# A change to a kernel

A Trainium2 kernel in raw Bass. Each change is traced through the code before it is run; then its result is given, and at the end why.

## The inputs

From the reference program:

~~~python
D_MODEL = 1024
BATCH = 1
SEQ = 256
DEPTH = 2
CHUNK = 64
HEAD_DIM = 64
ROT_DIM = HEAD_DIM // 4
ROPE_THETA = 500000.0
N_HEADS_A = 6
N_HEADS_B = 5
N_HEADS_C = 5
WIDTH_A = N_HEADS_A * HEAD_DIM
WIDTH_B = N_HEADS_B * HEAD_DIM
WIDTH_C = N_HEADS_C * HEAD_DIM
MIX_WIDTH = WIDTH_A + WIDTH_B + WIDTH_C
IDX_HEADS = 8
IDX_DIM = 64
TOPK_MAX = 256
PREV_CHUNKS = 8
BAND = (PREV_CHUNKS + 1) * CHUNK
REL_CLIP = 128
Q_BLOCK = 128
N_BRANCH = 3
FFN_HIDDEN = -(-8 * D_MODEL // (3 * 256)) * 256
RMS_EPS = 1e-6
FORGET_BIAS_LO = 2.0
FORGET_BIAS_HI = 6.0
SPLIT_SIZES = (WIDTH_A, WIDTH_A, WIDTH_A, IDX_HEADS * IDX_DIM, IDX_DIM, IDX_HEADS,
               3 * WIDTH_B, 3 * WIDTH_C, N_HEADS_C, N_BRANCH * D_MODEL)
IN_WIDTH = sum(SPLIT_SIZES)
N_MIXERS = 2
MOBA_HEADS = 16
MOBA_BLOCK = 256
MOBA_TOPK = 3
MOBA_Q_CHUNK = 32
DIL_GROUPS = ((128, 1), (512, 4), (2048, 16))
DIL_HEADS_PER_GROUP = 4
DIL_HEADS = DIL_HEADS_PER_GROUP * len(DIL_GROUPS)
DIL_BLOCK = 128
def setup_inputs(seed=0):
    out = dict(first_inputs(seed))
    for name, value in second_inputs(seed + 1).items():
        if name != "x":
            out[name + "_2"] = value
    return out
def setup_inputs(seed=0):
    import zlib
    import numpy as np
    out = dict(_drawn_inputs(seed))
    spreads = {}
    factors = {'ada_b': 3.32, 'norm1_g': 3.155}
    for name, (base, spread) in spreads.items():
        noise = np.random.default_rng([zlib.crc32(name.encode()), seed]).standard_normal(out[name].shape)
        drawn = base * np.exp(spread * noise) if base else spread * noise
        out[name] = __import__('jax').numpy.asarray(drawn.astype(out[name].dtype))
    for name, factor in factors.items():
        out[name] = (out[name] * factor).astype(out[name].dtype)
    return out
~~~

## The kernel

This version passes the check below. Parts that the changes do not touch are left out, as marked.

~~~python
from contextlib import ExitStack
import numpy as np
import concourse.bass as bass
from concourse import mybir
F32 = mybir.dt.float32
F32R = mybir.dt.float32r
I32 = mybir.dt.int32
ALU = mybir.AluOpType
ACT = mybir.ActivationFunctionType
AX_X = mybir.AxisListType.X
P = 128
S = 256
NT = S // P
D = 1024
KT = D // P
CW = 512
DEPTH = 2
DH = 64
# ... lines 19 to 21 left out
DFF = 4096
# ... lines 23 to 26 left out
ALPHA = (2.0 * DEPTH) ** 0.25
# ... lines 28 to 86 left out
    at, cols = {}, 0
    for name, a in parts:
        at[name] = (cols, cols + a.shape[1])
# ... lines 90 to 93 left out
        self.sem, self.name, self.known, self.new = sem, name, book[0], book[1]
        self.count = 0
    def mark(self, event):
        self.count += 1
        self.new[self.name, event] = self.count
        return 1
    def at(self, event):
        return self.known[self.name, event] if self.known else 1
# ... lines 102 to 104 left out
    pair = [0]
    def chunk(key, src, row0, ktiles, col0, ncols, steps=None):
# ... lines 107 to 111 left out
            u["tiles"] = [[(k0 + i, i)] for i in range(n)] if steps is None else steps[k0 // UNIT_K]
# ... lines 113 to 116 left out
    def vec(name, src, col0, ncols=CW):
# ... lines 118 to 125 left out
        return dict(key=("ada", l, c), kind="ada", units=units)
# ... lines 127 to 186 left out
        late = [ada(l, 8), ada(l, 9)] if l == 0 else []
# ... lines 188 to 191 left out
        for cc in range(D // CW):
# ... lines 193 to 197 left out
        for cc in range(D // CW):
# ... lines 199 to 217 left out
        for cc in range(1 if l + 1 < DEPTH else 0, D // CW):
# ... lines 219 to 221 left out
        heads = (MOBA_H, DIL_H)[i]
# ... lines 223 to 226 left out
        for cc in range(2):
# ... lines 228 to 231 left out
        for cc in range(2):
# ... lines 233 to 236 left out
    for kind in ("ada", "w"):
        for n, u in enumerate(u for u in stream if u["kind"] == kind):
            u["index"] = n
    last = {}
# ... lines 241 to 243 left out
        last[place] = c["key"]
# ... lines 245 to 253 left out
    kind = "MD"[i]
# ... lines 255 to 258 left out
def program(nc, ctx, dram, out, cat, book):
    chunks, stream = plan()
    by_key = {c["key"]: c for c in chunks}
# ... lines 262 to 285 left out
    X, _ = place("x_rows", [P, NT, D])
    O, _ = place("o_rows", [P, NT, D])
    HT, _ = place("turned", [P, KT + 1, 2, S], F32R)
    RAW, _ = place("raw_units", [P, NR, UNIT_K, CW])
    HI_, _ = place("hi_units", [P, NH, UNIT_K, CW], F32R)
    LO, _ = place("lo_units", [P, NH, UNIT_K, CW], F32R)
    VEC, _ = place("row_vectors", [P, NV, CW])
    PROJ, union = place("proj_rows", [P, NT, PROJ_W])
    GATES, gates_at = place("gate_rows", [P, NT, 3 * D])
    ADA_G, _ = place("ada_units", [P, NG, UNIT_K, CW], at=gates_at)
    AT, _ = place("turned_wide", [P, DFF // P, 2, S], F32R, at=union)
    TG, _ = place("ffn_tanh", [P, 2, NT, CW], at=union + FFN // P * 2 * S * 4)
    RT, _ = place("mlp_relu", [P, 2, NT, CW], at=union + DFF // P * 2 * S * 4)
    one_end = union + max(FFN // P * 2 * S * 4 + 2 * NT * CW * 4, NT * (PROJ_W + 3 * D) * 4)
    MOD, mod_at = place("mod_rows", [P, 6 * D], at=-(-one_end // 64) * 64)
    free_at = [mod_at]
    def in_mod(name, shape):
        t, at = place(name, shape, at=free_at[0])
# ... lines 304 to 306 left out
    QKT = in_mod("qk_turned", [P, 2, 2 * S])
# ... lines 308 to 311 left out
    QKV, _ = place("qkv_rows", [P, NT, 3 * D], at=union)
    RTMP, _ = place("rotary_tmp", [P, 2, CW], at=union + DFF // P * 2 * S * 4)
# ... lines 314 to 317 left out
    SM, _ = place("scores", [P, 3, 3 * P])
    PT, pt_at = place("probs_turned", [P, 2, 3 * P])
    MB, _ = place("bias_masks", [P, HB, S])
    CM, cm_at = place("forget_masks", [P, HC, 3 * P])
    ADA_M, _ = place("ada_units_2", [P, NC, UNIT_K, CW], at=pt_at)
    assert pt_at + NC * UNIT_K * CW * 4 <= cm_at + HC * 3 * P * 4
    n_const = cat["eps"][1]
    CON, _ = place("constants", [P, n_const])
    DILM, _ = place("dilated_masks", [P, 3, S], at=cm_at)
    SMALL, _ = place("small", [P, 420])
    SQ = SM[:, :, :].rearrange("p a b -> p (a b)")[:, 0:NT * CW].rearrange("p (t n) -> p t n", t=NT)
    POS, _ = place("positions_int", [P, NT], I32)
    RB, _ = place("rel_rows", [DEPTH * HB, 2 * REL + 1], at=cm_at)
    RE, _ = place("rel_extended", [DEPTH * HB, 3 * P], at=cm_at + 2048)
    assert max(top) <= nc.sbuf_usable_end, (max(top), nc.sbuf_usable_end)
    scratch = nc.dram_tensor("rel_scratch", [DEPTH * HB, 3 * P], F32)
    def con(name):
        a, b = cat[name]
        return CON[:, a:b]
# ... lines 337 to 345 left out
    MX, NM, RS, RR = (small(48) for _ in range(4))
    STAT = small(24)
    MV, RSTD, NMR = small(4), small(2), small(2)
# ... lines 349 to 355 stand in the diff
    N_SM = 3
    GATE_STEP = 2
    def sem(name):
# ... lines 359 to 371 left out
    vec_used = signal("vec_used")
    product = signal("product")
    drained = signal("drained")
# ... lines 375 to 377 left out
    rows = signal("rows")
    act_side = signal("act_side")
# ... lines 380 to 383 left out
    exped = signal("exped")
    p_in_psum = signal("p_in_psum")
    p_turned = signal("p_turned")
    p_turned_act = signal("p_turned_act")
    headed = signal("headed")
    head_out = signal("head_out")
    forget = signal("forget")
    chain = signal("chain")
# ... lines 392 to 407 left out
        if what in ("norm1_g", "norm2_g"):
            return drained, ("ada", ix[0], ix[1] + (2 if what == "norm1_g" else 8))
        if what in ("ada_b", "b_in", "b_gate"):
# ... lines 411 to 414 left out
    def _(sp):
# ... lines 416 to 418 left out
        for item in stream:
            if item["kind"] == "vec":
                n = item["index"]
                if n >= NV:
                    signal_, event = freed_by(vectors[n - NV])
# ... lines 424 to 434 left out
            if item["kind"] == "ada":
# ... lines 436 to 438 left out
                    sp.wait_ge(drained.sem, drained.at(("ffo", 0, 1)))
# ... lines 440 to 443 left out
                src = dram["ada_w"][l].rearrange("(p k) n -> p k n", p=P)[:, i * UNIT_K:(i + 1) * UNIT_K, c * CW:(c + 1) * CW]
                sp.dma_start(ada_raw(item), src).then_inc(ada_in[item["home"]][item["slot"]], 16)
            else:
                src, row0, n, col0, ncols = item["src"]
# ... lines 448 to 458 left out
                sp.wait_ge(vec_used.sem, vec_used.at(("ln_mlp_b", 1, 1)))
# ... lines 460 to 462 left out
    def _(pool):
        for u in (i for i in ring if i["kind"] == "w"):
            s, n, w = u["index"] % NH, u["n"], u["ncols"]
            pool.wait_ge(hi_ready.sem, hi_ready.at(u["index"]))
            for b in range(n):
                pool.tensor_tensor(LO[:, s, b, 0:w], RAW[:, u["slot"], b, 0:w], HI_[:, s, b, 0:w].bitcast(F32),
                                   ALU.subtract).then_inc(lo_ready.sem, lo_ready.mark((u["index"], b)))
    @block.tensor
# ... lines 471 to 481 stand in the diff
            s, w = u["index"] % NH, u["ncols"]
# ... lines 483 to 488 stand in the diff
                    passes = ((0, HI_), (0, LO), (1, HI_))
                    for q, (part, W) in enumerate(passes):
                        ins = pe.matmul(BANK[2 * c["pair"] + t][:, 0:w], xs[:, part, :], W[:, s, b, 0:w],
                                        start=(i == 0 and m == 0 and q == 0),
                                        stop=(i == len(c["units"]) - 1 and m == len(nt) - 1 and q == 2))
            if tiles[-1] == NT - 1:
# ... lines 495 to 508 stand in the diff
                pe.wait_ge(turned_lo.sem, turned_lo.at((tag, "tile", n - 2)))
            signal_, event = ready(t, half)
            pe.wait_ge(signal_.sem, signal_.at(event))
            for j in range(4):
                ins = pe.transpose(BANK[(TQ, TP)[n % 2]][:, j * P:(j + 1) * P],
                                   src[:, t, (4 * half + j) * P:(4 * half + j + 1) * P], con("ident"))
            ins.then_inc(turned.sem, turned.mark((tag, "tile", n)))
# ... lines 516 to 523 stand in the diff
                if i >= 2:
                    turn_tile(tag, src, i, ready)
            for i in range(SPLIT):
                pe.wait_ge(turned_lo.sem, turned_lo.at((tag, "tile", 2 + i // 2)))
                unit(c, i, A, (1,))
# ... lines 529 to 534 left out
                      start=True, stop=True).then_inc(product.sem, product.mark(c["key"]))
        def gemms(A, n=None, until=None):
# ... lines 537 to 543 left out
        def turn(tag, src, groups, n, ready, ntiles=KT):
# ... lines 545 to 547 left out
            signal_, event = ready(g)
# ... lines 549 to 557 left out
        def turn_and_start(tag, src, ready, A, ntiles=KT, turned_before=0, between=None):
            n_groups = -(-ntiles // 2)
            c = todo.pop(0)
            for n in range(n_groups + 1):
                if between and n == 2:
                    ada_sum(between)
                if turned_before <= n < n_groups:
                    turn(tag, src, range(n_groups), n, ready, ntiles)
# ... lines 566 to 572 stand in the diff
            for i in range(len(c["units"])):
                if i == 2 * last - 2:
                    turn_ffn(pe, turned, turned_lo, rows, drained, tag, last, width, BANK, TQ, TP, O, con)
# ... lines 576 to 584 stand in the diff
                    pe.wait_ge(qk_turned.sem, qk_turned.at((tag, h // 2)))
                    last = h + 1 - 2 * len(pipe["sb"])
                    if last >= 0:
                        by = exped if heads[last]["kind"] == "I" else masked
                        pe.wait_ge(by.sem, by.at((tag, last)))
                    if h == 0 and heads[0]["kind"] == "I":
                        pe.wait_ge(drained.sem, drained.at(("ada", tag, (7, 9)[tag])))
# ... lines 592 to 596 left out
                    for n in range(2):
                        rows_ = slice(n * DH, (n + 1) * DH)
                        pe.matmul(score_bank(pipe, h + n)[:, S:S + P], pipe["qk"][rows_, slot, 0:P], kk[rows_, 0:P], start=True, stop=True)\
                            .then_inc(scored.sem, scored.mark((tag, h + n)))
                if k < len(heads) and k % 2 == 0:
# ... lines 602 to 605 left out
                    with_k = one["kind"] != "I" or one["h"] == 0
                    for what, at in (("q", 0), ("k", S))[:2 if with_k else 1]:
                        for t in range(NT):
# ... lines 609 to 644 stand in the diff
            def weave(k, l=l):
                if 3 <= k < 3 + HC + 1:
                    forget_products(l, k - 3)
                if k >= GATE_STEP and todo[0]["key"][0:2] == ("gate", l):
                    c = todo[0]
                    unit(c, (k - GATE_STEP) % 4, HT)
                    if (k - GATE_STEP) % 4 == 3:
                        todo.pop(0)
# ... lines 653 to 659 left out
                        .then_inc(forget.sem, forget.mark((l, "cols")))
# ... lines 661 to 673 left out
            ready = lambda g: (head_out, (l, kinds[g]))
# ... lines 675 to 685 left out
            ready = lambda g: (drained, ("branch", l, g // 2, "A"))
            turn(("y", l), O, range(4), 0, ready)
            turn(("y", l), O, range(4), 1, ready)
            branch(1, "B")
# ... lines 690 to 697 stand in the diff
                    for what in ("ffg", "ffu"):
                        if (what, j) != ("ffg", 0):
                            c = todo.pop(0)
                            assert c["key"] == (what, l, j)
                            for i in range(len(c["units"])):
                                unit(c, i, HT)
# ... lines 704 to 732 stand in the diff
        c = by_key[key]
        if c["kind"] == "ada":
            e.wait_ge(product.sem, product.at(key))
# ... lines 736 to 741 stand in the diff
        else:
            e.wait_ge(unit_used.sem, unit_used.at(last_unit[key]))
        return BANK[2 * by_key[key]["pair"] + t]
    @block.scalar
    def _(act):
# ... lines 747 to 758 left out
        def prep_chunk(key, ahead=NH):
            prep(last_unit[key] + 1 + ahead)
        def turn_hi(tag, A, ntiles=KT, order=None, part=slice(None)):
            for m, g in list(enumerate(order or range(-(-ntiles // 2))))[part]:
                n = min(2, ntiles - 2 * g)
                act.wait_ge(turned.sem, turned.at((tag, g)))
                act.activation(A[:, 2 * g:2 * g + n, 0, :], BANK[(TQ, TP)[m % 2]][:, 0:n * S].rearrange("p (k s) -> p k s", k=n),
                               ACT.Copy).then_inc(turned_hi.sem, turned_hi.mark((tag, g)))
        def turn_hi_ffn(tag, j, n):
            for t in range(NT):
                act.wait_ge(turned.sem, turned.at((tag, j, t)))
                act.activation(AT[:, 4 * j:4 * j + n, 0, t * P:(t + 1) * P], BANK[(TQ, TP)[t]][:, 0:n * P].rearrange("p (k s) -> p k s", k=n),
                               ACT.Copy).then_inc(turned_hi.sem, turned_hi.mark((tag, j, t)))
        def turn_hi_tile(tag, A, n):
            t, half = n // 2, n % 2
            act.wait_ge(turned.sem, turned.at((tag, "tile", n)))
# ... lines 775 to 787 stand in the diff
            act.activation(NMR[:, 0:1], con("eps")[:, 0:1], ACT.Sqrt).then_inc(act_chain.sem, act_chain.mark(("table", tag)))
        def root(tag, dst, src, eps, scale):
            act.wait_ge(rows.sem, rows.at(("var", tag)))
            act.activation(dst, src, ACT.Sqrt, scale=scale, bias=con("eps")[:, eps:eps + 1])\
                .then_inc(act_side.sem, act_side.mark(("root", tag)))
        def across_norm(key, tag, rms, next_tag):
            m = min(SPLIT, len(by_key[key]["units"]))
            upto = last_unit[key] + 1 + NH - m
            prep(upto)
# ... lines 797 to 804 stand in the diff
                    prep(upto + min(m, 2 * t + half + 1))
                    if next_tag is not None:
                        turn_hi_tile(next_tag, HT, 2 * t + half)
        def attention(tag, heads, weave, pipe):
            for k in range(len(heads) + (pipe["turn"] if pipe["act_copies"] else pipe["score"])):
                weave(k)
                if k < len(heads) and k % 2 == 0:
                    hd, p = heads[k], k // 2
                    bank = BANK[TQ]
# ... lines 814 to 816 left out
                        act.wait_ge(scored.sem, scored.at((tag, 2 * (p - pipe["n_qk"]) + 1)))
# ... lines 818 to 844 left out
                        act.wait_ge(headed.sem, headed.at((tag, h - pipe["n_pt"])))
# ... lines 846 to 856 left out
        for what, dst in (("sin", SIN), ("cos", COS)):
# ... lines 858 to 862 left out
        for half in range(2):
# ... lines 864 to 867 left out
        for l in range(DEPTH):
# ... lines 869 to 880 left out
            first = by_key[("gate", l, 0)]["units"][0]["index"]
# ... lines 882 to 885 left out
            def weave(k, l=l):
                if k == 1:
                    act.wait_ge(rows.sem, rows.at(("nabs", l)))
                    act.activation(ZE, ZA, ACT.Exp).then_inc(act_side.sem, act_side.mark(("ze", l)))
                if k == 2:
                    act.wait_ge(rows.sem, rows.at(("zu", l)))
                    act.activation(ZL, ZU, ACT.Ln).then_inc(act_side.sem, act_side.mark(("zl", l)))
                prep(first + min(max(k - GATE_STEP, 0) + 1, 4 * N_GATE) + 3)
                if k >= 6 + GATE_STEP and (k - 6 - GATE_STEP) % 4 == 0:
                    gate_tanh((k - 6 - GATE_STEP) // 4)
# ... lines 896 to 909 left out
            n_ff = -(-FFN // CW)
            for j in range(n_ff):
                n = min(CW, FFN - j * CW)
                prep_chunk(("ffg", l, j))
                banks = product_ready(act, ("ffg", l, j))
                for t in range(NT):
                    if j >= 2:
                        act.wait_ge(drained.sem, drained.at(("ffu", l, j - 2)))
                    ins = act.activation(TG[:, j % 2, t, 0:n], banks[t][:, 0:n], ACT.Tanh, scale=0.5)
                ins.then_inc(act_side.sem, act_side.mark(("tg", l, j)))
                if j:
                    turn_hi_ffn(("a", l), j - 1, CW // P)
                prep_chunk(("ffu", l, j))
            first = by_key[("ffo", l, 0)]["units"][0]["index"]
            prep(first + 2 * n_ff - 4 + NH)
# ... lines 925 to 931 stand in the diff
            for j in range(-(-3 * len(heads) * DH // CW)):
                prep_chunk(("qkv", i, j))
            attention(("two", i), heads, lambda k: None, TWO)
            if i == 1:
                act.wait_ge(rows.sem, rows.at("group_max"))
                act.activation(MX[:, 0:3 * 4 * NT], NM[:, 0:3 * 4 * NT], ACT.Exp, scale=-1.0)\
                    .then_inc(act_side.sem, act_side.mark("group_exp"))
# ... lines 939 to 941 left out
            for j in range(DFF // CW):
                prep_chunk(("mi", i, j))
                banks = product_ready(act, ("mi", i, j))
                if j >= 2:
                    act.wait_ge(rows.sem, rows.at(("a2", i, j - 2)))
# ... lines 947 to 951 left out
            first = by_key[("mo", i, 0)]["units"][0]["index"]
# ... lines 953 to 957 left out
    def _(dve):
        v = nc.vector
        step = [0]
        def link(ins):
            step[0] += 1
            ins.then_inc(chain.sem, chain.mark(step[0]))
            dve.wait_ge(chain.sem, step[0])
        def tell(ins, signal_, event):
            ins.then_inc(signal_.sem, signal_.mark(event))
            dve.wait_ge(signal_.sem, signal_.at(event))
        def say(ins, event):
            tell(ins, rows, event)
# ... lines 970 to 978 left out
        def may_begin(l, c):
            earlier = [key for key in ada_order[:ada_order.index(("ada", l, c))] if key[2] % 2 == c % 2]
# ... lines 981 to 1002 left out
        def ada_drain(key):
            _, l, c = key
            cols = slice(c * CW, (c + 1) * CW)
            b = vec_ready(dve, ("ada_b", l, c))
            bank = product_ready(dve, key)[0]
# ... lines 1008 to 1016 left out
        def before(key):
# ... lines 1018 to 1027 left out
        def turn_lo(tag, A, ntiles=KT, order=None, part=slice(None)):
# ... lines 1029 to 1040 left out
        def turn_lo_tile(tag, A, n):
            t, half = n // 2, n % 2
            dve.wait_ge(turned_hi.sem, turned_hi.at((tag, "tile", n)))
# ... lines 1044 to 1053 stand in the diff
                dve.wait_ge(act_side.sem, act_side.at(("squares", tag, half)))
            say(v.tensor_tensor(STAT[:, 0:NT], STAT[:, 0:NT], STAT[:, 2:2 + NT], ALU.add), ("var", tag))
            dve.wait_ge(act_side.sem, act_side.at(("root", tag)))
            link(v.reciprocal(RR[:, 0:NT], RSTD))
        def h_rows(tag, shift, halves=range(2)):
            for half in halves:
                for t in range(NT):
                    cols = slice(half * CW, (half + 1) * CW)
# ... lines 1062 to 1064 left out
        def across_norm(take, norm, next_tag):
            take(0, 0)
            take(0, 1)
            norm(0)
# ... lines 1069 to 1077 stand in the diff
                turn_lo_tile(next_tag, HT, 3)
        def reciprocal_root(tag, t):
            dve.wait_ge(act_side.sem, act_side.at(("root", (tag, t))))
            link(v.reciprocal(RR[:, t:t + 1], RSTD[:, t:t + 1]))
        def across_rms(key, gain, factor, tag, coef, shift, next_tag):
            def take(t, step):
                if step == 0:
# ... lines 1085 to 1110 stand in the diff
                        say(ins, ("h", tag, t, half))
            across_norm(take, norm, next_tag)
# ... lines 1113 to 1118 stand in the diff
                if 0 <= h < len(heads):
                    hd = heads[h]
                    if hd["kind"] == "I":
                        dve.wait_ge(exped.sem, exped.at((tag, h)))
# ... lines 1123 to 1130 left out
                    else:
                        dve.wait_ge(scored.sem, scored.at((tag, h)))
                        if h >= N_SM and heads[h - N_SM]["kind"] != "I":
                            dve.wait_ge(p_in_psum.sem, p_in_psum.at((tag, h - N_SM)))
                        m1, m0 = mask_of(hd)
                        m = 2 * h
                        bank = score_bank(pipe, h)
# ... lines 1138 to 1155 stand in the diff
                if h % 2 == 0:
                    dve.wait_ge(exped.sem, exped.at((tag, h + 1)))
                    link(v.reciprocal(RR[:, m:m + 4], RS[:, m:m + 4]))
                dve.wait_ge(headed.sem, headed.at((tag, h)))
# ... lines 1160 to 1202 left out
        for l in range(DEPTH):
# ... lines 1204 to 1279 left out
            def weave(k, l=l):
                if k in (1, 2):
                    log_forget(k - 1)
                if k == 3:
                    dve.wait_ge(forget.sem, forget.at((l, "cols")))
                    link(v.tensor_copy(F8, BANK[TP][:, 0:2 * HC]))
                    logf_wide(0)
                elif 4 <= k < 4 + HC:
                    c = k - 4
                    dve.wait_ge(forget.sem, forget.at((l, c)))
                    v.scalar_tensor_tensor(CM[:, c, 0:S], BANK[TP][:, 0:S], F8[:, HC + c:HC + c + 1], con("causal"), ALU.subtract, ALU.add)
                    link(v.scalar_tensor_tensor(CM[:, c, S:S + P], BANK[TP][:, 0:P], F8[:, c:c + 1], con("causal")[:, P:S], ALU.subtract, ALU.add))
                    if c + 1 < HC:
                        logf_wide(c + 1)
                if HI - HB <= k < HI:
                    h = k - (HI - HB)
                    dve.wait_ge(bias_in[h], 16 * (l + 1))
                    link(v.scalar_tensor_tensor(MB[:, h, :], MB[:, h, :], 1 / SCALE, con("band")[:, ::-1], ALU.mult, ALU.add))
# ... lines 1298 to 1317 left out
            def branch_out(cc, b):
# ... lines 1319 to 1322 left out
                banks = product_ready(dve, key)
# ... lines 1324 to 1347 left out
            def add_to_x(key, gain, factor, coef):
                cc = key[-1]
                before(key)
                banks = product_ready(dve, key)
                for t in range(NT):
                    ins = v.scalar_tensor_tensor(banks[t][:, :], banks[t][:, :], factor, MOD[:, gain + cc * CW:gain + (cc + 1) * CW], ALU.mult, ALU.mult)
# ... lines 1354 to 1364 stand in the diff
            for j in range(n_ff):
                n = min(CW, FFN - j * CW)
                kg, ku = ("ffg", l, j), ("ffu", l, j)
                before(kg)
                banks = product_ready(dve, kg)
                dve.wait_ge(act_side.sem, act_side.at(("tg", l, j)))
# ... lines 1371 to 1377 left out
                banks = product_ready(dve, ku)
# ... lines 1379 to 1384 left out
            following = ("n1", l + 1) if more else "final"
            add_to_x(("ffo", l, 0), 5 * D, 1.0, D if more else None)
            across_rms(("ffo", l, 1), 5 * D, 1.0, following, D if more else None, 0,
                       following if more else ("x", 0))
        stats = STAT.rearrange("p (t c s) -> p t c s", t=NT, c=2)
# ... lines 1390 to 1427 stand in the diff
                        say(ins, ("h", tag, 0, half))
            across_norm(take, norm, next_tag)
        for i in range(2):
# ... lines 1431 to 1433 left out
            for j in range(-(-w // CW)):
                key = ("qkv", i, j)
                n = min(CW, w - j * CW)
                banks = product_ready(dve, key)
                rot = max(0, min(n, 2 * nh * DH - j * CW))
                for t in range(NT):
                    if rot:
                        r = rot // DH
                        four = lambda a: a.rearrange("p (h two d) -> p h two d", two=2, d=DH // 2)
                        wide = lambda name: con(name).rearrange("p (two d) -> p two d", two=2).unsqueeze(1).to_broadcast([P, r, 2, DH // 2])
# ... lines 1444 to 1458 left out
            else:
# ... lines 1460 to 1467 left out
                n2 = 4 * NT
# ... lines 1469 to 1494 left out
                    dve.wait_ge(turned.sem, turned.at((("a2", i), j - 2, 1)))
# ... lines 1496 to 1504 left out
    signal_, event = (drained, ("ffu", tag[1], j)) if tag[0] == "a" else (rows, (*tag, j))
# ... lines 1506 to 1520 left out
def traced(nc, arrays, cat, book):
    dram = {}
    for name, a in arrays.items():
        short = name.removeprefix("in_").removesuffix("_2")
        dram[short] = nc.dram_tensor(name, a.shape, mybir.dt.from_np(a.dtype), kind="ExternalInput").ap()
# ... lines 1526 to 1538 left out
~~~

## The check

Each version is built for the chip and then run in the instruction-level simulator with its race detector on. The run must end, and the outputs must be finite and agree with the reference within bounds. A version can fail by a data race, a semaphore race, a deadlock, NaN or inf, wrong values, a read of memory that it has not written, or a refusal by the build. The simulator fills memory that was never written with NaN and refuses most reads of bytes that still belong to an earlier tile.

## Change 1, to the kernel above

~~~diff
--- before.py
+++ after.py
@@ -349,7 +349,7 @@
     BANK = [ctx.enter_context(nc.psum_tensor(f"bank{i}", [P, CW], F32)) for i in range(8)]
     SB_ = (4, 5)
     TQ, TP = 6, 7
-    ONE = dict(score=1, turn=3, weigh=4, qk=QKT, pt=PT, n_pt=2, n_qk=2, sb=(SB_,), tp=(TP,), act_copies=False)
+    ONE = dict(score=1, turn=3, weigh=3, qk=QKT, pt=PT, n_pt=2, n_qk=2, sb=(SB_,), tp=(TP,), act_copies=False)
     TWO = dict(score=3, turn=5, weigh=7, qk=QKT2, pt=PT2, n_pt=3, n_qk=3, sb=(SB_, (0, 2)), tp=(TP, 3, 1), act_copies=True)
     def score_bank(pipe, h):
         return BANK[pipe["sb"][h // 2 % len(pipe["sb"])][h % 2]]
@@ -471,11 +471,17 @@
     def _(pe):
         todo = [c for c in chunks]
         def pair_free(c):
+            what, i, *half = c["before"]
+            if half == [1] and what in ("wo", "mo") or c["before"] == ("ffo", 1, 1):
+                pe.wait_ge(vec_used.sem, vec_used.at(("final_g", 1) if what == "ffo" else ({"wo": "ln_mix_b", "mo": "ln_mlp_b"}[what], i, 1)))
+                return
+            if half == [1] and what in ("wout", "ffo"):
+                pe.wait_ge(act_side.sem, act_side.at(("x rows", c["before"], 1)))
             if c["before"][0] == "mi":
                 pe.wait_ge(act_side.sem, act_side.at(("relu", *c["before"][1:])))
             else:
                 pe.wait_ge(drained.sem, drained.at(c["before"]))
-        def unit(c, i, A, tiles=range(NT)):
+        def unit(c, i, A, tiles=range(NT), between=None):
             u = c["units"][i]
             if i == 0 and tiles[0] == 0 and c["before"] is not None:
                 pair_free(c)
@@ -483,6 +489,8 @@
             nt = [(a, b) for tile in u["tiles"] for a, b in tile]
             for t in tiles:
                 for m, (a, b) in enumerate(nt):
+                    if m and between:
+                        between()
                     if t == tiles[0]:
                         pe.wait_ge(lo_ready.sem, lo_ready.at((u["index"], b)))
                     xs = A[:, a, :, t * P:(t + 1) * P]
@@ -495,14 +503,17 @@
                 ins.then_inc(unit_used.sem, unit_used.mark(u["index"]))
             elif i == len(c["units"]) - 1:
                 ins.then_inc(product.sem, product.mark(("first tile", c["key"])))
-        def ending(A):
+        def ending(A, following=None):
             c = todo.pop(0)
             n = len(c["units"])
             for i in range(n - SPLIT):
                 unit(c, i, A)
             for t in range(NT):
                 for i in range(max(0, n - SPLIT), n):
-                    unit(c, i, A, (t,))
+                    last = following is not None and (t, i) == (NT - 1, n - 1)
+                    unit(c, i, A, (t,), (lambda: turn_tile(*following[:2], 0, following[2])) if last else None)
+            if following is not None:
+                turn_tile(*following[:2], 1, following[2])
         def turn_tile(tag, src, n, ready):
             t, half = n // 2, n % 2
             if n >= 2:
@@ -516,8 +527,6 @@
         def beginning(tag, src, ready, A):
             c = todo.pop(0)
             assert len(c["units"]) == SPLIT
-            turn_tile(tag, src, 0, ready)
-            turn_tile(tag, src, 1, ready)
             for i in range(SPLIT):
                 pe.wait_ge(turned_lo.sem, turned_lo.at((tag, "tile", i // 2)))
                 unit(c, i, A, (0,))
@@ -566,7 +575,7 @@
                 if n:
                     pe.wait_ge(turned_lo.sem, turned_lo.at((tag, n - 1)))
                     unit(c, n - 1, A)
-        def wide(tag, n, name):
+        def wide(tag, n, name, following):
             c = todo.pop(0)
             last = n - 1
             width = (FFN - last * CW if name == "ffo" else CW) // P
@@ -576,9 +585,30 @@
                 pe.wait_ge(turned_lo.sem, turned_lo.at((tag, i // 2, 1)))
                 unit(c, i, AT)
             sums()
-            ending(AT)
+            ending(AT, following)
         def attention(tag, heads, src, weave, pipe):
             real = lambda h: 0 <= h < len(heads) and heads[h]["kind"] != "I"
+            n_tp = len(pipe["tp"])
+            def weigh_head(h):
+                if real(h):
+                    bank = BANK[pipe["tp"][h % n_tp]]
+                    copied = p_turned_act if pipe["act_copies"] and h % 2 else p_turned
+                    pe.wait_ge(copied.sem, copied.at((tag, h)))
+                    v = heads[h]["v"]
+                    pt = pipe["pt"][:, h % pipe["n_pt"], :]
+                    pe.matmul(bank[:, 384:448], pt[:, 0:P], src[:, 0, v:v + DH], start=True, stop=True)
+                    pe.matmul(bank[:, 448:512], pt[:, P:2 * P], src[:, 0, v:v + DH], start=True, stop=False)
+                    pe.matmul(bank[:, 448:512], pt[:, 2 * P:3 * P], src[:, 1, v:v + DH], start=False, stop=True)\
+                        .then_inc(headed.sem, headed.mark((tag, h)))
+            def turn_head(h):
+                if real(h):
+                    pe.wait_ge(exped.sem, exped.at((tag, h)))
+                    if real(h - n_tp):
+                        pe.wait_ge(head_out.sem, head_out.at((tag, h - n_tp)))
+                    bank = BANK[pipe["tp"][h % n_tp]]
+                    for at, cols in ((0, slice(S, S + P)), (P, slice(0, P)), (2 * P, slice(P, S))):
+                        ins = pe.transpose(bank[:, at:at + P], SM[:, h % N_SM, cols], con("ident"))
+                    ins.then_inc(p_in_psum.sem, p_in_psum.mark((tag, h)))
             for k in range(len(heads) + pipe["weigh"]):
                 h = k - pipe["score"]
                 if 0 <= h < len(heads) and h % 2 == 0:
@@ -609,36 +639,30 @@
                             cols = KEY2[:, t, :] if one[what] == two[what] else src[:, t, one[what]:one[what] + 2 * DH]
                             ins = pe.transpose(BANK[TQ][:, at + t * P:at + (t + 1) * P], cols, con("ident"))
                     ins.then_inc(qk_in_psum.sem, qk_in_psum.mark((tag, k // 2)))
-                n_tp = len(pipe["tp"])
-                h = k - pipe["weigh"]
-                if real(h):
-                    bank = BANK[pipe["tp"][h % n_tp]]
-                    copied = p_turned_act if pipe["act_copies"] and h % 2 else p_turned
-                    pe.wait_ge(copied.sem, copied.at((tag, h)))
-                    v = heads[h]["v"]
-                    pt = pipe["pt"][:, h % pipe["n_pt"], :]
-                    pe.matmul(bank[:, 384:448], pt[:, 0:P], src[:, 0, v:v + DH], start=True, stop=True)
-                    pe.matmul(bank[:, 448:512], pt[:, P:2 * P], src[:, 0, v:v + DH], start=True, stop=False)
-                    pe.matmul(bank[:, 448:512], pt[:, 2 * P:3 * P], src[:, 1, v:v + DH], start=False, stop=True)\
-                        .then_inc(headed.sem, headed.mark((tag, h)))
-                weave(k)
-                h = k - pipe["turn"]
-                if real(h):
-                    pe.wait_ge(exped.sem, exped.at((tag, h)))
-                    if real(h - n_tp):
-                        pe.wait_ge(head_out.sem, head_out.at((tag, h - n_tp)))
-                    bank = BANK[pipe["tp"][h % n_tp]]
-                    for at, cols in ((0, slice(S, S + P)), (P, slice(0, P)), (2 * P, slice(P, S))):
-                        ins = pe.transpose(bank[:, at:at + P], SM[:, h % N_SM, cols], con("ident"))
-                    ins.then_inc(p_in_psum.sem, p_in_psum.mark((tag, h)))
+                if pipe["turn"] == pipe["weigh"]:
+                    turn_head(k - pipe["turn"])
+                    weave(k)
+                    weigh_head(k - pipe["weigh"])
+                else:
+                    weigh_head(k - pipe["weigh"])
+                    weave(k)
+                    turn_head(k - pipe["turn"])
+        def x_rows(i):
+            def ready(t, half):
+                if t == 0:
+                    return rows, ("h", "final" if i == 0 else ("end2", 0), 0, half)
+                return vec_used, ("final_g", half) if i == 0 else ("ln_mlp_b", 0, half)
+            return ready
         pe.wait_ge(const_in, 16)
         for c in range(3):
             ada_sum(todo.pop(0))
         for l in range(DEPTH):
+            n1_rows = lambda t, half: (rows, ("h", ("n1", 1), t, half))
+            n2_rows = lambda t, half, l=l: (rows, ("h", ("n2", l), t, half))
             if l == 0:
                 turn_and_start(("n1", l), O, lambda g: (rows, ("h", ("n1", l), g // 2)), HT, between=todo.pop(0))
             else:
-                beginning(("n1", l), O, lambda t, half: (rows, ("h", ("n1", l), t, half)), HT)
+                beginning(("n1", l), O, n1_rows, HT)
             gemms(HT, until=("proj",))
             heads = heads_one()
             pe.wait_ge(drained.sem, drained.at(("proj", l, N_PROJ - 1)))
@@ -690,8 +714,8 @@
             branch(1, "A")
             turn_and_start(("y", l), O, ready, AT, turned_before=2)
             sums()
-            ending(AT)
-            beginning(("n2", l), O, lambda t, half: (rows, ("h", ("n2", l), t, half)), HT)
+            ending(AT, (("n2", l), O, n2_rows))
+            beginning(("n2", l), O, n2_rows, HT)
             n_ff = -(-FFN // CW)
             for j in range(n_ff):
                 if j < n_ff:
@@ -704,29 +728,25 @@
                         sums()
                         if what == "ffg" and j:
                             turn_ffn(pe, turned, turned_lo, rows, drained, ("a", l), j - 1, min(CW, FFN - (j - 1) * CW) // P, BANK, TQ, TP, O, con)
-            wide(("a", l), n_ff, "ffo")
+            wide(("a", l), n_ff, "ffo", (("n1", 1), O, n1_rows) if l + 1 < DEPTH else (("x", 0), X, x_rows(0)))
         for i in range(2):
             heads = heads_two(i)
-            def start(t, half, i=i):
-                if t == 0:
-                    return rows, ("h", "final" if i == 0 else ("end2", 0), 0, half)
-                return vec_used, ("final_g", half) if i == 0 else ("ln_mlp_b", 0, half)
-            beginning(("x", i), X, start, HT)
+            beginning(("x", i), X, x_rows(i), HT)
             gemms(HT, until=("qkv",))
             pe.wait_ge(drained.sem, drained.at(("qkv", i, -(-3 * len(heads) * DH // CW) - 1)))
             attention(("two", i), heads, QKV, lambda k: None, TWO)
             turn_and_start(("o2", i), O, lambda g: (rows, "weighted") if i else (head_out, (("two", 0), len(heads) - 1 if g else 3)),
                            HT, len(heads) * DH // P)
-            ending(HT)
-            beginning(("m", i), X, lambda t, half, i=i: (vec_used, ("ln_mix_b", i, half)) if t else
-                      (rows, ("h", ("mid", i), 0, half)), HT)
+            m_rows = lambda t, half, i=i: (vec_used, ("ln_mix_b", i, half)) if t else (rows, ("h", ("mid", i), 0, half))
+            ending(HT, (("m", i), X, m_rows))
+            beginning(("m", i), X, m_rows, HT)
             for j in range(DFF // CW):
                 if j:
                     c = todo.pop(0)
                     for u in range(len(c["units"])):
                         unit(c, u, HT)
                     turn_ffn(pe, turned, turned_lo, rows, drained, ("a2", i), j - 1, CW // P, BANK, TQ, TP, O, con)
-            wide(("a2", i), DFF // CW, "mo")
+            wide(("a2", i), DFF // CW, "mo", (("x", 1), X, x_rows(1)) if i == 0 else None)
         assert not todo
     last_unit = {c["key"]: c["units"][-1]["index"] for c in chunks if c["kind"] == "gemm"}
     def product_ready(e, key):
@@ -736,6 +756,8 @@
             return [BANK[SB_[key[2] % 2]]]
         e.wait_ge(unit_used.sem, unit_used.at(last_unit[key]))
         return [BANK[2 * c["pair"] + t] for t in range(NT)]
+    def pair_banks(key):
+        return [BANK[2 * by_key[key]["pair"] + t] for t in range(NT)]
     def tile_ready(e, key, t):
         if t == 0:
             e.wait_ge(product.sem, product.at(("first tile", key)))
@@ -775,13 +797,13 @@
             act.activation(A[:, 4 * half:4 * half + 4, 0, t * P:(t + 1) * P],
                            BANK[(TQ, TP)[n % 2]][:, :].rearrange("p (k s) -> p k s", k=4), ACT.Copy)\
                 .then_inc(turned_hi.sem, turned_hi.mark((tag, "tile", n)))
-        def squares(tag, half, event, tiles=range(NT)):
+        def squares(tag, half, event, tiles=range(NT), banks=None):
             signal_, name = event
             act.wait_ge(signal_.sem, signal_.at(name))
             if half:
                 act.wait_ge(act_side.sem, act_side.at(("squares", tag, 0)))
             for t in tiles:
-                ins = act.activation(SQ[:, t, :], X[:, t, half * CW:(half + 1) * CW], ACT.Square,
+                ins = act.activation(SQ[:, t, :], banks[t][:, :] if banks else X[:, t, half * CW:(half + 1) * CW], ACT.Square,
                                      accum_out=STAT[:, 2 * half + t:2 * half + t + 1])
             ins.then_inc(act_side.sem, act_side.mark(("squares", tag, half) if len(tiles) == NT else ("squares", tag, half, *tiles)))
         def bring_root_table(tag):
@@ -797,8 +819,12 @@
             bring_root_table(tag)
             for t in range(NT):
                 if rms:
-                    squares(tag, 1, (drained, key if t else (*key, "first tile")), (t,))
+                    banks = pair_banks(key)
+                    squares(tag, 1, (rows, ("x", key, t)), (t,), banks)
                     root((tag, t), RSTD[:, t:t + 1], STAT[:, t:t + 1], 0, 1.0 / D)
+                    if tag != "final":
+                        act.activation(X[:, t, CW:2 * CW], banks[t][:, :], ACT.Copy)\
+                            .then_inc(act_side.sem, act_side.mark(("x rows", key, t)))
                 else:
                     root((tag, t), RSTD[:, t:t + 1], MV[:, 2 * t + 1:2 * t + 2], 1, 1.0)
                 for half in range(2):
@@ -925,7 +951,7 @@
             turn_hi_ffn(("a", l), n_ff - 1, (FFN - (n_ff - 1) * CW) // P)
             following = ("n1", l + 1) if l + 1 < DEPTH else "final"
             prep_chunk(("ffo", l, 0))
-            squares(following, 0, (drained, ("ffo", l, 0)))
+            squares(following, 0, (drained, ("ffo", l, 0)), banks=pair_banks(("ffo", l, 0)) if l + 1 == DEPTH else None)
             across_norm(("ffo", l, 1), following, True, following if l + 1 < DEPTH else ("x", 0))
         for i in range(2):
             heads = heads_two(i)
@@ -1044,10 +1070,10 @@
             part = A[:, 4 * half:4 * half + 4, :, t * P:(t + 1) * P]
             tell(v.tensor_tensor(part[:, :, 1, :], BANK[(TQ, TP)[n % 2]][:, :].rearrange("p (k s) -> p k s", k=4),
                                  part[:, :, 0, :].bitcast(F32), ALU.subtract), turned_lo, (tag, "tile", n))
-        def scaled(half, coef, tiles=range(NT)):
+        def scaled(half, coef, tiles=range(NT), to=None):
             for t in tiles:
                 cols = slice(half * CW, (half + 1) * CW)
-                ins = v.tensor_tensor(O[:, t, cols], X[:, t, cols], MOD[:, coef + half * CW:coef + (half + 1) * CW], ALU.mult)
+                ins = v.tensor_tensor(to[t][:, :] if to else O[:, t, cols], X[:, t, cols], MOD[:, coef + half * CW:coef + (half + 1) * CW], ALU.mult)
             link(ins)
         def root_of_squares(tag):
             for half in range(2):
@@ -1069,9 +1095,9 @@
             if next_tag is not None:
                 turn_lo_tile(next_tag, HT, 0)
             take(1, 0)
+            take(1, 1)
             if next_tag is not None:
                 turn_lo_tile(next_tag, HT, 1)
-            take(1, 1)
             norm(1)
             if next_tag is not None:
                 turn_lo_tile(next_tag, HT, 2)
@@ -1085,26 +1111,34 @@
                     bank = tile_ready(dve, key, t)
                     link(v.scalar_tensor_tensor(bank[:, :], bank[:, :], factor, MOD[:, gain + CW:gain + 2 * CW], ALU.mult, ALU.mult))
                     return
-                xs = X[:, t, CW:2 * CW]
-                bank = BANK[2 * by_key[key]["pair"] + t]
-                tell(v.tensor_tensor(xs, xs, bank[:, :], ALU.add), drained, key if t else (*key, "first tile"))
+                earlier = {("ffo", 0): ("wout", 0, 1), ("wout", 1): ("ffo", 0, 1), ("ffo", 1): ("wout", 1, 1)}.get(key[:2])
+                if earlier:
+                    dve.wait_ge(act_side.sem, act_side.at(("x rows", earlier, t)))
+                bank = pair_banks(key)[t]
+                say(v.tensor_tensor(bank[:, :], X[:, t, CW:2 * CW], bank[:, :], ALU.add), ("x", key, t))
             def norm(t):
+                first, second = pair_banks((*key[:2], 0))[t], pair_banks(key)[t]
                 if coef is not None:
-                    scaled(1, coef, (t,))
+                    ins = v.tensor_tensor(BANK[SB_[t]][:, :], second[:, :], MOD[:, coef + CW:coef + 2 * CW], ALU.mult)
+                    second = BANK[SB_[t]]
+                    if t:
+                        tell(ins, drained, key)
+                    else:
+                        link(ins)
                 if t == 0:
                     dve.wait_ge(act_side.sem, act_side.at(("squares", tag, 0)))
                 dve.wait_ge(act_side.sem, act_side.at(("squares", tag, 1, t)))
                 say(v.tensor_tensor(STAT[:, t:t + 1], STAT[:, t:t + 1], STAT[:, 2 + t:3 + t], ALU.add), ("var", (tag, t)))
                 reciprocal_root(tag, t)
-                for half in range(2):
+                for half, bank in ((0, first), (1, second)):
                     cols = slice(half * CW, (half + 1) * CW)
                     if coef is not None:
-                        say(v.scalar_tensor_tensor(O[:, t, cols], O[:, t, cols], RR[:, t:t + 1],
+                        say(v.scalar_tensor_tensor(O[:, t, cols], bank[:, :], RR[:, t:t + 1],
                                                    MOD[:, shift + half * CW:shift + (half + 1) * CW], ALU.mult, ALU.add),
                             ("h", tag, t, half))
                         continue
                     g = vec_ready(dve, ("final_g", half))
-                    ins = v.scalar_tensor_tensor(X[:, t, cols], X[:, t, cols], RR[:, t:t + 1], g, ALU.mult, ALU.mult)
+                    ins = v.scalar_tensor_tensor(X[:, t, cols], bank[:, :], RR[:, t:t + 1], g, ALU.mult, ALU.mult)
                     if t:
                         vec_free(("final_g", half), ins)
                     else:
@@ -1113,6 +1147,17 @@
         def vec_free(name, ins):
             tell(ins, vec_used, name)
         def attention(tag, heads, mask_of, weave, pipe, outputs, late=None):
+            n_tp = len(pipe["tp"])
+            real = lambda h: 0 <= h < len(heads) and heads[h]["kind"] != "I"
+            def put_out(h):
+                if real(h):
+                    outputs(h, heads[h], BANK[pipe["tp"][h % n_tp]])
+            def copy_turned(h):
+                if real(h) and not (pipe["act_copies"] and h % 2):
+                    dve.wait_ge(p_in_psum.sem, p_in_psum.at((tag, h)))
+                    if real(h - pipe["n_pt"]):
+                        dve.wait_ge(headed.sem, headed.at((tag, h - pipe["n_pt"])))
+                    tell(v.tensor_copy(pipe["pt"][:, h % pipe["n_pt"], :], BANK[pipe["tp"][h % n_tp]][:, 0:3 * P]), p_turned, (tag, h))
             for k in range(len(heads) + pipe["weigh"]):
                 weave(k)
                 h = k - pipe["score"]
@@ -1138,18 +1183,13 @@
                         v.tensor_tensor_reduce(SM[:, h % N_SM, S:S + P], bank[:, S:S + P], m0, -SCALE, -PICKED, ALU.add, ALU.min, NM[:, m:m + 1])
                         tell(v.tensor_tensor_reduce(SM[:, h % N_SM, 0:S], bank[:, 0:S], m1, -SCALE, -PICKED, ALU.add, ALU.min, NM[:, m + 1:m + 2]),
                              masked, (tag, h))
-                n_tp = len(pipe["tp"])
-                h = k - pipe["weigh"]
-                if 0 <= h < len(heads) and heads[h]["kind"] != "I":
-                    outputs(h, heads[h], BANK[pipe["tp"][h % n_tp]])
-                if late:
+                if pipe["turn"] == pipe["weigh"]:
+                    copy_turned(k - pipe["turn"])
                     late(k)
-                h = k - pipe["turn"]
-                if 0 <= h < len(heads) and heads[h]["kind"] != "I" and not (pipe["act_copies"] and h % 2):
-                    dve.wait_ge(p_in_psum.sem, p_in_psum.at((tag, h)))
-                    if h >= pipe["n_pt"] and heads[h - pipe["n_pt"]]["kind"] != "I":
-                        dve.wait_ge(headed.sem, headed.at((tag, h - pipe["n_pt"])))
-                    tell(v.tensor_copy(pipe["pt"][:, h % pipe["n_pt"], :], BANK[pipe["tp"][h % n_tp]][:, 0:3 * P]), p_turned, (tag, h))
+                    put_out(k - pipe["weigh"])
+                else:
+                    put_out(k - pipe["weigh"])
+                    copy_turned(k - pipe["turn"])
         def scaled_output(tag):
             def put(h, hd, bank):
                 m = 2 * h
@@ -1354,11 +1394,11 @@
                 link(ins)
                 for t in range(NT):
                     xs = X[:, t, cc * CW:(cc + 1) * CW]
-                    ins = v.tensor_tensor(xs, xs, banks[t][:, :], ALU.add)
+                    ins = v.tensor_tensor(banks[t][:, :] if coef is None else xs, xs, banks[t][:, :], ALU.add)
                 tell(ins, drained, key)
                 after(key)
                 if coef is not None:
-                    scaled(cc, coef)
+                    scaled(cc, coef, to=banks)
             add_to_x(("wout", l, 0), 2 * D, 0.5, 4 * D)
             across_rms(("wout", l, 1), 2 * D, 0.5, ("n2", l), 4 * D, 3 * D, ("n2", l))
             n_ff = -(-FFN // CW)
@@ -1390,38 +1430,33 @@
         def residual(key):
             banks = product_ready(dve, key)
             for t in range(NT):
-                xs = X[:, t, 0:CW]
-                ins = v.scalar_tensor_tensor(xs, xs, ALPHA, banks[t][:, :], ALU.mult, ALU.add)
+                ins = v.scalar_tensor_tensor(banks[t][:, :], X[:, t, 0:CW], ALPHA, banks[t][:, :], ALU.mult, ALU.add)
+            link(ins)
+            for t in range(NT):
+                ins = v.bn_stats(stats[:, t, 0, :], banks[t][:, :])
             tell(ins, drained, key)
-            for t in range(NT):
-                ins = v.bn_stats(stats[:, t, 0, :], X[:, t, 0:CW])
-            link(ins)
         def across_ln(key, tag, names, next_tag):
             g_name, b_name, i = names
             def take(t, step):
-                xs = X[:, t, CW:2 * CW]
                 if step == 0:
                     bank = tile_ready(dve, key, t)
-                    ins = v.scalar_tensor_tensor(xs, xs, ALPHA, bank[:, :], ALU.mult, ALU.add)
-                    if t:
-                        tell(ins, drained, key)
-                    else:
-                        link(ins)
+                    link(v.scalar_tensor_tensor(bank[:, :], X[:, t, CW:2 * CW], ALPHA, bank[:, :], ALU.mult, ALU.add))
                 else:
-                    link(v.bn_stats(stats[:, t, 1, :], xs))
+                    link(v.bn_stats(stats[:, t, 1, :], pair_banks(key)[t][:, :]))
             def norm(t):
                 say(v.bn_aggr(MV[:, 2 * t:2 * t + 2], STAT[:, 12 * t:12 * t + 12]), ("var", (tag, t)))
                 reciprocal_root(tag, t)
                 for half in range(2):
                     xs = X[:, t, half * CW:(half + 1) * CW]
+                    bank = pair_banks(key if half else (*key[:2], 0))[t][:, :]
                     g = vec_ready(dve, (g_name, i, half))
-                    ins = v.scalar_tensor_tensor(xs, xs, MV[:, 2 * t:2 * t + 1], g, ALU.subtract, ALU.mult)
+                    ins = v.scalar_tensor_tensor(bank, bank, MV[:, 2 * t:2 * t + 1], g, ALU.subtract, ALU.mult)
                     if t:
                         vec_free((g_name, i, half), ins)
                     else:
                         link(ins)
                     b = vec_ready(dve, (b_name, i, half))
-                    ins = v.scalar_tensor_tensor(xs, xs, RR[:, t:t + 1], b, ALU.mult, ALU.add)
+                    ins = v.scalar_tensor_tensor(xs, bank, RR[:, t:t + 1], b, ALU.mult, ALU.add)
                     if t:
                         vec_free((b_name, i, half), ins)
                     else:
~~~

### Trace

1. Hunks in order.
- `ONE`: `weigh` 4 to 3; bank TP=7, `PT`, `SM`.
- `pair_free`: new waits on `vec_used` and `act_side` "x rows"; `unit` gains `between`.
- `ending(A, following)` turns tiles 0 and 1 (TQ, TP); `beginning` loses them; `wide` passes `following`.
- PE `attention`: `turn_head`, `weave`, `weigh_head` order when turn equals weigh.
- PE call sites: `n1_rows`, `n2_rows`, `x_rows`, `m_rows`.
- `pair_banks`; ACT `squares` reads banks; ACT copies the bank to `X[:, t, CW:2*CW]` and marks "x rows".
- DVE `scaled(to=)`; `take(1, 1)` moved; `across_rms` works in pair banks and `BANK[SB_[t]]` (4, 5).
- DVE `attention` reordered; `add_to_x` (when `coef` is None), `residual`, `across_ln` keep sums in PSUM.

2. PE ending against DVE. `unit(..., (1,), between)` calls `turn_tile(tag, src, 0)` on each `m > 0`. Unit i pairs with the four k-tiles of group i in `beginning` (8 tiles, `i // 2`), giving two tiles a unit and one call. For FFN 2816 there are 22 tiles, 11 units. A last unit with one tile would lose the mark; lines 107-116 are left out. `turn_tile(0)` waits ("h", tag, 0, 0). DVE reaches it through `take(0,0)` ("first tile", already issued), `take(0,1)`, `norm(0)`. None needs tile 1's product, so no cycle. The transposes go to bank 6; the zero region of a first matmul is its own bank (the Trainium skill, PSUM page), so the open group in the pair bank survives.

3. `take(1, 1)` before `turn_lo_tile(1)`. DVE waits `unit_used` of the last unit, which PE issues before `turn_tile(1)`. ACT order is squares t=0, root, copy, `turn_hi_tile` 0 and 1, squares t=1 (waits ("x", key, 1)). DVE says ("x", key, 1) before it needs `turned_hi` tile 1. The chain moves forward.

4. Half-0 pair bank. `add_to_x` does `tell(ins, drained, key)`, then `scaled(cc, coef, to=banks)` writes the same banks, and `norm(t)` reads `first` later. Does `drained` free the pair too early? The next owner of pair (wout, l, 0) has `before` = (wout, l, 0), so `half == [0]`, and waits only `drained`. Chunk 1 of wout takes the other pair (`2*pair+t`, scores and turns hold 4-7), so that owner is ("ffg", l, 0) in `beginning`. Its unit 0, tile 0 is preceded by `pe.wait_ge(turned_lo..., "tile", 0)`, which follows `norm(0)` in full on DVE. Tile 1 writes follow `turned_lo` tile 2, after `norm(1)`. Both DVE uses end in a wait: `scaled` in `link`, the reads in `norm(t)` in `say`. Closed by those two waits. The same holds for `residual` and `across_ln`, and for "final", where ACT's `squares(following, 0, banks=...)` completes before `norm(0)` passes `("squares", tag, 0)`.

5. Half-1 pair. For wout and (ffo, 0, 1), PE waits ("x rows", key, 1) and `drained` key, told after DVE reads `second` at t=1. For (ffo, 1, 1), wo and mo, PE waits the last `vec_free`, which sits on the last read of the bank. Every name is marked. Free of conflict.

6. ACT and DVE on the half-1 bank in `across_rms`. DVE writes it and says ("x", key, t). Then ACT `squares` waits that event and reads `banks[t]`. DVE `norm(t)` at once runs `tensor_tensor(BANK[SB_[t]], second, MOD...)`, reading the same bank; its wait on ("squares", tag, 1, t) comes after. Two engines read one bank with no order, first at ("wout", 0, 1), t=0. The Trainium skill, PSUM page, says reads against reads on one bank and quadrant by ScalarE and VectorE raise a collision on the chip. Whether the detector flags read against read is not shown. ACT's later copy reads `banks[t]` while DVE reads `first` and bank 4 or 5, different banks. For "final", DVE reads `second` after the root, and ACT has no copy. So this read pair is a real hazard.

7. Banks 4 and 5 as scratch. `norm(t)` writes `BANK[SB_[t]]` when `coef` is set. The same banks hold ada products: `product_ready` returns `BANK[SB_[key[2] % 2]]`. PE calls `sums()` just before `ending(AT)` for wout and in `wide`. DVE calls `before(key)` and `after(key)` in `add_to_x`, which appear to drain ada chunks; lines 1016-1027 are left out. If a product placed by `sums()` is drained after `across_rms`, DVE overwrites it first. In the other direction, PE's next ada matmul into bank 4 or 5 waits on `drained` of an earlier ada chunk (`may_begin` pattern). Next `sums()` comes after `beginning` and ("ffg", l, 0), whose tile-1 units wait `turned_lo` tile 3, after `norm(1)`; that direction closes. The first direction is open on printed lines.

8. ACT copy into `X[:, t, CW:2*CW]`. DVE's read of it in `take(t,1)` precedes ("x", key, t), which ACT waited. Later reads wait ("x rows", earlier, t). The map covers (ffo,0), (wout,1), (ffo,1). For "final", DVE writes X after that wait. ACT's `squares` half 0 reads X columns 0:512 after `drained`. Ordered.

9. Operands. `tensor_tensor(bank, X, bank)` and `scalar_tensor_tensor(bank, bank, MV, g)` take one PSUM tensor input each; writes are fp32. `bn_stats` reads fp32 PSUM. ACT Square reads PSUM into SBUF. All within the access table.

10. ONE attention, weigh=3, n_tp=1. PE at k: `turn_head(h)` waits `exped` h and `head_out` h-1, writes TP 0:384; `weave(k)` runs `forget_products(l, k-3)` for k=3..8 into TP; `weigh_head(h)` waits `p_turned`. Heads order starts with "I" kinds (`heads[0]["kind"] == "I"`, 8 index heads), so h=k-3 in 0..5 is not real during forget steps, and TP carries one user. `len(heads)+3` trips still reach the last head. DVE: `copy_turned(h)`, `late(k)`, `put_out(h)`; the put waits `headed` h, then PE's next turn waits `head_out`. For even h, the put waits `exped` h+1, which needs `masked` h+1, told at k=h+2, earlier. `SM` slot h%3: masking head k-1 waits `p_in_psum` of h-3 = k-4, turned at PE step k-1. No cycle. Gate units: 24 heads give k up to 26, covering 24 units from k=2 to 25; at k=26 `todo[0]` is no longer a gate. ACT's gate lines are unchanged. `late` is always given for ONE, else the build fails; its call is left out.

11. TWO drops `late(k)`; TWO's call is left out, and the default is None.

12. Weighing. No deadlock and no illegal operand appears. Step 6 shows an unordered ACT read and DVE read of one PSUM bank, certain as a lack of order, uncertain as a reported fault. Step 7 leaves a possible overwrite of ada banks. The step 6 pair is met first, at ("wout", 0, 1), tile 0, and both waits release on the same ("x", key, 0) event, so the accesses overlap. The forecast is a PSUM bank conflict reported as a data race.

Verdict before the run: it fails with a data race (chance of passing: 42 in 100).

### Result

The version failed with a data race.

~~~text
PsumBankConflict: PSUM bank conflict (core 0): Activation READ(bank2) and the earlier DVE READ(bank2) both use PSUM bank 2, partitions 0-31, and nothing orders them: the earlier instruction is DVE instruction #417 and engine Activation is only synchronized with DVE instructions through #416.
Prior Instruction I-14589 : DVE TensorTensor wait:S[rows]>=16 out=[dt.float32@bank4_set:[[512, 128], [1, 512]]] in=[dt.float32@bank2_set:[[512, 128], [1, 512]], dt.float32@mod_rows_62_set+4608:[[6144, 128], [1, 512]]] op=AluOpType.mult  update:S[chain]++1
Current Instruction I-11820 : ACT Activation wait:S[act_side]>=15 out=[dt.float32@scores_71_set:[[1152, 128], [1, 512]], dt.float32@small_78_set+388:[[420, 128], [1, 1]]] in=[dt.float32@bank2_set:[[512, 128], [1, 512]], 0, 1, 0] func=ActivationFunctionType.Square  update:S[act_side]++1
~~~

## Trying a fix

Step 6 found this fault: ACT's `Square` I-11820 and DVE's multiply I-14589 (#417, into bank4) both read bank2 on partitions 0-31. ACT is synchronized only through DVE #416, the `("x", key, t)` sum. The multiply can fall after `squares`, yet before ACT's later copy of that bank.

~~~diff
--- before.py
+++ after.py
@@ -1119,4 +1119,7 @@
             def norm(t):
                 first, second = pair_banks((*key[:2], 0))[t], pair_banks(key)[t]
+                if t == 0:
+                    dve.wait_ge(act_side.sem, act_side.at(("squares", tag, 0)))
+                dve.wait_ge(act_side.sem, act_side.at(("squares", tag, 1, t)))
                 if coef is not None:
                     ins = v.tensor_tensor(BANK[SB_[t]][:, :], second[:, :], MOD[:, coef + CW:coef + 2 * CW], ALU.mult)
@@ -1126,7 +1129,4 @@
                     else:
                         link(ins)
-                if t == 0:
-                    dve.wait_ge(act_side.sem, act_side.at(("squares", tag, 0)))
-                dve.wait_ge(act_side.sem, act_side.at(("squares", tag, 1, t)))
                 say(v.tensor_tensor(STAT[:, t:t + 1], STAT[:, t:t + 1], STAT[:, 2 + t:3 + t], ALU.add), ("var", (tag, t)))
                 reciprocal_root(tag, t)
~~~

The multiply now waits for `("squares", tag, 1, t)` and finishes before `("var", (tag, t))` is said. ACT's `root` waits for that event and its copy follows, so both ACT reads are ordered against DVE. No event count changes and no wait cycle appears. The risks are an undrained ada product in banks 4 and 5 and the shortened `late` loop, both resting on left-out lines; a pass is somewhat more likely. Chance of passing: 66 in 100.

The patched version passed the check.

The pass confirms that the unordered pair was the fault and that nothing else in the version stops the check; the patched version was not run on a chip. The patch cures it. ACT's `squares` and DVE's multiply no longer overlap, and `root` still waits through `("var", (tag, t))` behind both. The in-bank sums, the copy to `X` and the scratch in banks 4 and 5 all stay. The forecast names the two risks that rested on left-out lines.

## Why change 1 failed

The rule comes from the Trainium skill, PSUM page: two engines may not use one bank and quadrant at the same time, reads against reads included. A chip would be harmed: overlap raises `PSUM_COLLISION`, and colliding readers mostly get wrong data. Before the change, `squares` and `scaled` both read `X` in SBUF, where this bank rule does not apply.

The trace in hindsight. Step 6 decided it, with the right pair, key and tile; the message settles that the detector flags read against read. Step 6 also holds where it clears ACT's later copy, because `root` waits for an event that DVE says after its multiply; the patch keeps that order. Step 2 is wrong that unit i pairs with the four k-tiles of group i: `beginning` waits for turned tile `i // 2`, so two units share the four k-tiles of one turned tile. The verdict does not turn on this. Steps 2, 7, 10 and 11 rested partly on left-out lines, and step 10's head order and count of 24 were inferred. The patched version keeps the scratch in banks 4 and 5, the `between` calls and the shorter attention loop, so its pass clears those doubts in the simulator only.

To carry over. When a change moves a value from SBUF into a PSUM bank, list every TensorE, ScalarE and VectorE access to that bank and find what orders each cross-engine pair that shares a 32-partition quadrant, reads against reads included. One event that releases both readers orders neither against the other.
